# A change to a kernel

A Trainium2 kernel in raw Bass. Each change is traced through the code before it is run; then its result is given, and at the end why.

## The inputs

From the reference program:

~~~python
D_MODEL = 1024
BATCH = 1
SEQ = 512
DEPTH = 2
MIX_WIDTH = D_MODEL
A_HEADS = 4
A_HEAD_DIM = MIX_WIDTH // 2 // A_HEADS
A_WIDTH = A_HEADS * A_HEAD_DIM
B_HEADS = 4
B_HEAD_DIM = MIX_WIDTH // 2 // B_HEADS
B_WIDTH = B_HEADS * B_HEAD_DIM
IN_AB = A_WIDTH + 2 * B_WIDTH
CONV_WIDTH = 31
POOL_WINDOWS = (2, 4, 8, 16)
C_GROUPS = len(POOL_WINDOWS)
C_GROUP_DIM = D_MODEL // C_GROUPS
D_FF = int(math.ceil((8 * D_MODEL / 3) / 256) * 256)
N_EVEN = (DEPTH + 1) // 2
N_ODD = DEPTH // 2
RMS_EPS = 1e-6
LN_EPS = 1e-5
GRID_W = 64
CTX_LEN = 256
N_MIXERS = 2
BLOCK = 128
WINDOW = 128
HEAD_DIM = 64
A_HEADS_2 = D_MODEL // HEAD_DIM
A_KV_HEADS = max(1, A_HEADS_2 // 8)
B_HEADS_2 = D_MODEL // (2 * HEAD_DIM)
D_FF_2 = 4 * D_MODEL
N_MOD = 6
ROPE_BASE = 10000.0
SUBLN_EPS = 1e-5
NEG_INF = -1e30
DEEPNORM_ALPHA = (2 * DEPTH) ** 0.25
DEEPNORM_BETA = (8 * DEPTH) ** -0.25
N_A_LAYERS = (DEPTH + 1) // 2
N_B_LAYERS = DEPTH // 2
_drawn_inputs = setup_inputs
def setup_inputs(seed=0):
    out = dict(first_inputs(seed))
    for name, value in second_inputs(seed + 1).items():
        if name != "x":
            out[name + "_2"] = value
    return out
def setup_inputs(seed=0):
    import zlib
    import numpy as np
    out = dict(_drawn_inputs(seed))
    spreads = {}
    factors = {'conv_b': 3.7,
     'conv_ln_b': 7.282,
     'ctx_2': 3.409,
     'b_ada_2': 3.13,
     'a_wq_2': 5.403,
     'a_wk_2': 5.316,
     'a_sink_2': 8.0,
     'b_lq1_2': 64.0,
     'b_lk1_2': 64.0,
     'b_lq2_2': 8.0,
     'b_lk2_2': 64.0,
     'b_subln_g_2': 8.0}
    for name, (base, spread) in spreads.items():
        noise = np.random.default_rng([zlib.crc32(name.encode()), seed]).standard_normal(out[name].shape)
        drawn = base * np.exp(spread * noise) if base else spread * noise
        out[name] = __import__('jax').numpy.asarray(drawn.astype(out[name].dtype))
    for name, factor in factors.items():
        out[name] = (out[name] * factor).astype(out[name].dtype)
    return out
~~~

## The kernel

This version passes the check below. Parts that the changes do not touch are left out, as marked.

~~~python
import math
from contextlib import ExitStack
import numpy as np
import concourse.bass as bass
import concourse.mybir as mybir
F32 = mybir.dt.float32
F32R = mybir.dt.float32r
BF16 = mybir.dt.bfloat16
ALU = mybir.AluOpType
ACT = mybir.ActivationFunctionType
AX_X = mybir.AxisListType.X
P = 128
D = 1024
KT = D // P
T = 512
C = 256
TT = T + C
BLK = 2048
HALF = BLK // 2
RING = 3
QT = T // P
NTT = TT // P
DH = 64
HEADS_A = 4
TAPS = 31
PADC = TAPS // 2
UP = T + 2 * PADC
EDGE = 8
# ... lines 29 to 45 left out
SUB_OVER = 2.0 ** 48
Q_TILES = [*range(QT, NTT), *range(QT)]
UNITS = [(g, e, n, h) for g in range(2) for e in range(2) for n in Q_TILES for h in range(4)]
N_UNITS = len(UNITS)
LEAD = 3
TAKE_AT = {first + 2 * h: (g, e, h) for first, g, e in ((15, 0, 1), (33, 1, 0), (63, 1, 1)) for h in range(4)}
KEYS_AT = 28
V_FIRST = 2
# ... lines 54 to 62 stand in the diff
B_WOUT = B_WIN + 6
FF_BLOCKS = 5 * FF_IT + 2
B_FF = [B_WOUT + 4, B_WOUT + 4 + FF_BLOCKS + 1]
B_POOL = B_FF[0] + FF_BLOCKS
B_KV = B_FF[1] + FF_BLOCKS
B_WQA = B_KV + 2
B_WOA = B_WQA + 4
ML_BLOCKS = 2 * ML_IT
# ... lines 71 to 74 left out
N_BLOCKS = B_ML1 + ML_BLOCKS
B_ML = [B_ML0, B_ML1]
def is_ada(b):
    for first in B_FF:
        at = b - first
# ... lines 80 to 86 left out
SPLITS = [0]
# ... lines 88 to 90 left out
ADA_GROUP = 32
# ... lines 92 to 101 left out
N_VEC = _n
def build(nc, ins, out):
    ctx = ExitStack()
    with ctx:
# ... lines 106 to 114 left out
        tiles = {n: KT for n in norms}
# ... lines 116 to 133 left out
        for kind, steps in (("ff", FF_IT), ("ml", ML_IT)):
            pair = (kind + "0", kind + "1")
# ... lines 136 to 147 left out
        def sem(name):
            name = shared.get(name, (name, 0))[0]
            if name not in sems:
                sems[name] = ctx.enter_context(nc.semaphore(name))
            return sems[name]
        def when(name, count):
            return sem(name), count + shared.get(name, (name, 0))[1]
        def block_used(b):
            return when("w_used", 2 * b + 2)
        def z_ready(engine, bank):
            if bank in (4, 7):
                engine.wait_ge(*when("w_used", 2 * B_POOL + (1 if bank == 4 else 2)))
            else:
                engine.wait_ge(*when("map_done", 1 if bank in (0, 2, 6) else 2 if bank in (1, 3) else 3))
        X = sb("X", [P, KT, TT])
        Ahi = sb("Ahi", [P, KT, TT], F32R)
        Ahi_at = nc.sbuf_base - 4 * KT * TT
        Alo = sb("Alo", [P, KT, TT], F32R)
        whi = sb("whi", [P, RING, BLK], F32R)
        raw = sb("raw", [P, RING, BLK])
        wlo = nc.alloc_sbuf_tensor_at("wlo", [P, RING, BLK], F32R, offset=nc.sbuf_base - 4 * RING * BLK)
        tmp = sb("tmp", [P, 4, TT])
# ... lines 170 to 173 left out
        vec = sb("vec", [P, N_VEC])
        ident = sb("ident", [P, P])
        ones = sb("ones", [P, P])
        epsr = sb("epsr", [P, 3])
# ... lines 178 to 187 left out
        ARENA = 16128
        arena = sb("arena", [P, ARENA])
        arena_at = nc.sbuf_base - 4 * ARENA
        def carve(at, *shape):
            n = int(np.prod(shape))
            assert at + n <= ARENA, (at, shape)
# ... lines 194 to 199 left out
        hhi = nc.alloc_sbuf_tensor_at("hhi", [P, 3, 2, TT], F32R, offset=arena_at)
        hlo = nc.alloc_sbuf_tensor_at("hlo", [P, 3, 2, TT], F32R, offset=arena_at + 4 * 6 * TT)
        H_END = 12 * TT
        csil, _ = carve(ARENA - KT * ADA_GROUP, KT, ADA_GROUP)
        halves, HALVES_END = carve(H_END, 2, TT)
        dft, at = carve(0, 2, QT, T)
        upad, at = carve(at, 4, UP)
        conv, at = carve(at, 4, T)
        pf, at = carve(at, 4, T)
        zz, at = carve(at, 2, QT * 256)
        csd, at = carve(at, 256)
# ... lines 211 to 216 stand in the diff
        wins, at = carve(HALVES_END, 4, BANDW)
        eye, at = carve(at, BANDW)
        assert at <= HALVES_END + 4 * T
        ending = nc.alloc_sbuf_tensor_at("ending", [P, 2, 4, 2 * P], F32R, offset=arena_at + 4 * HALVES_END)
        arow, at = carve(HALVES_END + 4 * T, 2, 256)
        band = nc.alloc_sbuf_tensor_at("band", [P, 4, BANDW], F32R, offset=arena_at + 4 * at)
        edge = nc.alloc_sbuf_tensor_at("edge", [P, 4, 2, EDGE], F32R, offset=arena_at + 4 * (at + 4 * BANDW))
        icnt, at = carve(at + 4 * BANDW + 8 * EDGE, 4, 2 * EDGE)
        assert at <= ARENA - KT * ADA_GROUP
        O, O_END = carve(0, KT, TT)
        cosq, at = carve(HALVES_END, T)
        sinq, at = carve(at, T)
        masks, base = carve(at, 2, P)
        swapA = halves[:, :, 0:T]
        vT = tmp[:, 1, :]
        kh, kl = (std_r[:, :], Alo[:, 0, :]), (rstd_r[:, :], Alo[:, 1, :])
        probA = [tmp[:, i, 0:641] for i in (2, 3, 0, 1)]
        ptA0, at = carve(O_END, 5, T)
        assert at <= H_END
        kd, at = carve(base, 2, TT)
        vA, at = carve(at, NTT, P)
# ... lines 238 to 247 left out
        aT, at = carve(O_END, NTT, T)
        assert at <= H_END
        vB, at = carve(H_END, NTT, 256)
        assert at == HALVES_END
        q0 = nc.alloc_sbuf_tensor_at("q0", [P, KT, TT], F32R, offset=arena_at)
        at = base - 2 * P
        k012 = nc.alloc_sbuf_tensor_at("k012", [P, 3, TT], F32R, offset=arena_at + 4 * at)
        q1 = nc.alloc_sbuf_tensor_at("q1", [P, KT, 256], F32R, offset=arena_at + 4 * (at + 3 * TT))
        assert at + 3 * TT + KT * 256 <= ARENA
        qB = (q0[:, :, T:TT], q1[:, :, :])
        kB = [[k012[:, 0, :], k012[:, 1, :]], [k012[:, 2, :], rstd_r[:, :]]]
        ps = ctx.enter_context(nc.psum_tensor("ps", [P, 8, 512], F32))
        psf = ps[:, :, :].rearrange("p b n -> p (b n)")
        def turn_at(u):
            return 4 * 512 if u < 7 else 0
        def window(n):
            return (max(0, n - 1), min(QT, n + 2)) if n < QT else (0, 0)
        means, roots, inv = std[:, 0:TT // 4], std[:, 192:192 + TT // 4], std[:, 384:384 + TT // 4]
        def conv_root(h):
# ... lines 267 to 272 stand in the diff
            return [*range(*window(n)), *range(QT, NTT)]
        def scores_at(u, n):
            mid = 2 * (u % 2) * 512 + 512
            return mid if len(keys(n)) == 4 else mid + C - len(keys(n)) * P
        def v(name, i, n=1):
            a = _cols[name][0] + i
            return vec[:, a:a + n]
# ... lines 280 to 283 left out
        def _(sp):
            def load_small(name, dst):
                sp.dma_start(dst, ins[name]).then_inc(sem("small"), 16)
            def load(b, slot, half):
                sp.dma_start(raw[:, slot, half * HALF:(half + 1) * HALF],
                             ins["stream"][b, :, half * HALF:(half + 1) * HALF]).then_inc(sem(f"raw{slot}{half}"), 16)
            for h in range(2):
                sp.dma_start(X[:, 4 * h:4 * h + 4, 0:T], ins["xT"][:, 4 * h:4 * h + 4, :]).then_inc(sem(f"x{h}"), 16)
            sp.dma_start(ident[:, :], ins["ident"]).then_inc(sem("unit"), 16)
            sp.dma_start(vec[:, :], ins["vec"]).then_inc(sem("vec"), 16)
            for b in range(RING):
                for half in range(2):
                    load(b, b, half)
            load_small("csd", csd)
# ... lines 298 to 304 stand in the diff
                        load(RING * i + s, s, half)
            for b in range(N_BLOCKS // RING * RING, N_BLOCKS):
                for half in range(2):
                    sp.wait_ge(*when("w_used", 2 * (b - RING) + half + 1))
                    load(b, b % RING, half)
            for h in range(2):
                sp.wait_ge(*when("l4_res", 4 * h + 4))
                sp.dma_start(out[:, 4 * h:4 * h + 4, :], X[:, 4 * h:4 * h + 4, 0:T]).then_inc(sem("stored"), 16)
            sp.wait_ge(*when("stored", 32))
        @block.gpsimd
        def _(pool):
            def split(s, half, loaded, nth):
                part = slice(half * HALF, (half + 1) * HALF)
                pool.wait_ge(*when(f"raw{s}{half}", loaded))
                pool.sem_inc(sem("w_turn"), 1)
                pool.tensor_scalar(whi[:, s, part], raw[:, s, part], 1.0, 1.0, ALU.mult, ALU.mult).then_inc(sem("w_hi"), 1)
                pool.wait_ge(*when("w_hi", nth))
                pool.tensor_tensor(wlo[:, s, part], raw[:, s, part], whi[:, s, part], ALU.subtract).then_inc(sem("w_split"), 1)
# ... lines 323 to 325 left out
            def split_run(first, end):
                a, z = -(-first // RING), end // RING
                if z - a < 2:
                    for b in range(first, end):
                        split_block(b)
                    return
                for b in range(first, a * RING):
                    split_block(b)
                with pool.Fori(0, z - a) as i:
                    for s in range(RING):
                        split_block(a * RING + s, 2 * RING * i, i)
                for b in range(z * RING, end):
                    split_block(b)
# ... lines 339 to 352 left out
            def band_matrices():
                pool.wait_ge(*when("y_done", HEADS_A))
# ... lines 355 to 360 left out
                pool.tensor_scalar(eye[:, P:2 * P], ident[:, :], 1.0, None, ALU.mult).then_inc(sem("bands"), 1)
# ... lines 362 to 370 left out
                first, last = P - 2 * EDGE, 2 * P + 2 * EDGE
                for g in range(4):
# ... lines 373 to 376 left out
                    pool.tensor_tensor(wins[:, g, first:last], src[:, first - back:last - back],
                                       src[:, first + ahead:last + ahead], ALU.add).then_inc(sem("bands"), 1)
# ... lines 379 to 381 left out
                for g in range(4):
                    pool.wait_ge(*when("bands", 34 + g + 1))
                    pool.tensor_tensor(band[:, g, :], wins[:, g, :], eye, ALU.subtract).then_inc(sem("bands"), 1)
                pool.wait_ge(*when("bands", 42))
                for side in range(2):
                    own = band[:, :, P:3 * P] if side == 0 else band[:, :, 0:2 * P]
                    e0, r0 = (0, EDGE) if side == 0 else (2 * P - EDGE, 0)
                    rest = slice(r0, r0 + 2 * P - EDGE)
# ... lines 390 to 396 stand in the diff
            split_swiglu(1)
            split_run(B_KV, ring_end(B_WOA))
            for u in range(N_UNITS):
                pool.wait_ge(*when("denA", u + 1))
                prob = probA[u % 4][:, 1:1 + len(keys(UNITS[u][2])) * P]
                pool.tensor_scalar(prob, prob, sm[:, u % 8, 2:3], 1.0, ALU.mult, ALU.mult).then_inc(sem("pA"), 1)
            def norm_residual(name, use, cols):
                width = sum(n for _, n in cols)
                pool.wait_ge(*when(f"{name}_kept", 1))
                for i in range(KT + 1):
                    if i < KT:
                        pool.tensor_tensor(X[:, i, 0:width], X[:, i, 0:width], rstd[:, 0:width], ALU.mult).then_inc(sem(f"{name}_y"), 1)
                    if i >= 1:
                        pool.wait_ge(*when(f"{name}_y", i))
                        pool.tensor_scalar(X[:, i - 1, 0:width], X[:, i - 1, 0:width], rg[:, use, i - 1:i], rb[:, use, i - 1:i], ALU.mult,
                                           ALU.add).then_inc(sem(f"{name}_res"), 1)
            split_run(ring_end(B_WOA), ring_end(B_ML0 + 2))
            norm_residual("l1", 1, X_CTX)
            split_run(ring_end(B_ML0 + 2), ring_end(B_QKV + 2))
# ... lines 416 to 420 left out
        def _(pe):
            def product(dst, cols, b, off, rhs, k, kn):
                mm = None
                for w, part in ((whi, 0), (whi, 1), (wlo, 0)):
                    for c, (c0, n) in enumerate(cols):
                        mm = pe.matmul(dst[c], w[:, b % RING, off:off + P], rhs(k, part, c0, n),
                                       start=(k == 0 and w is whi and part == 0), stop=(k == kn - 1 and w is wlo))
                return mm
            def a_rhs(k, part, c0, n):
# ... lines 430 to 432 left out
            def columns(name, blocks, cols, dsts, ready=None):
                for k in range(KT):
                    if ready:
                        pe.wait_ge(*when(ready, k + 1))
                    for n, (ws, at) in enumerate(blocks):
                        if k % 4 == 0:
                            pe.wait_ge(*when("w_split", ws + (k // 4 + 1)))
                        for j in range(2):
                            mm = product(dsts[2 * n + j], cols, at, k * 256 + j * P, a_rhs, k, KT)
                            if j == 0 and k == KT - 1:
                                mm.then_inc(sem(name), 1)
                            if j == 1 and k == 3 and n == 0:
                                mm.then_inc(sem("w_used"), 1)
                            if j == 1 and k == KT - 1:
                                mm.then_inc(sem("w_used"), 2 if n else 1)
# ... lines 448 to 461 left out
            def norm_squares(name, cols):
                for k in range(KT):
                    pe.wait_ge(*when(f"{name}_sq", k + 1))
                    quarters(SQUARES[name], cols, tmp[:, k % 4, :], k).then_inc(sem(f"{name}_sum"), 1)
# ... lines 466 to 475 left out
            def done(mm, name, ends_block):
                mm.then_inc(sem("w_used" if ends_block else name), 2 if ends_block else 1)
            def dense(name, b0, cols, ready, first_two=True):
                slots = 8 // len(cols)
                dst = [[ps[:, (j % slots) * len(cols) + c, 0:n] for c, (_, n) in enumerate(cols)] for j in range(8)]
                blocks = [(SPLITS[b0 + i], b0 + i) for i in range(4)]
                for i in ((0, 2, 3) if ready else range(4)):
# ... lines 483 to 485 left out
                    columns(f"{name}_done", blocks[i:i + 1 + both], cols, dst[2 * i:], ready if both else None)
            pe.wait_ge(*when("setup", 1))
            pe.wait_ge(*when("unit", 16))
            norm_squares("n1", X_ONLY)
            win = [(SPLITS[B_WIN + i], B_WIN + i) for i in range(6)]
            banks = [[ps[:, j, :]] for j in range(8)]
            columns("win_done", win[0:2], X_ONLY, banks[0:4], "n1_out")
            columns("win_done", win[2:3], X_ONLY, banks[4:6])
# ... lines 494 to 500 stand in the diff
                mm = pe.matmul(ps[:, 4 + c, :], csd[:, c * P:(c + 1) * P], fmap, start=True, stop=True)
            mm.then_inc(sem("csm_done"), 1)
            for h in range(HEADS_A):
# ... lines 504 to 577 stand in the diff
                    for g in range(4):
                        k = 4 * half + g
                        mm = pe.matmul(ps[ADA_GROUP * g:ADA_GROUP * (g + 1), 6 + e, 0:256], csil[:, k, :],
                                       raw[:, at % RING, k * 256:(k + 1) * 256], start=(half == 0), stop=(half == 1),
                                       skip_group_check=True)
                    mm.then_inc(sem("w_used"), 1)
            def ada_select(name, pairs):
                pe.wait_ge(*when(f"{name}_arow", 2 * pairs))
# ... lines 586 to 589 left out
            def down_job(name, i, ws, at, m, rhs, cols, slots):
                if m % 4 == 0:
                    pe.wait_ge(*when("w_split", ws + (m // 4 + 1)))
# ... lines 593 to 596 left out
                mm.then_inc(sem("w_used" if m % 4 == 3 else f"{name}_down"), 1)
            def swiglu(f, name, ready):
                B0 = B_FF[f]
                def up(i, at, more, rounds):
                    for part in range(2):
                        ada(at + 2 * part, part, rounds)
                        pe.wait_ge(*when(f"{name}_silu" if part == 0 else f"{name}_mul", 2 * i))
# ... lines 604 to 614 left out
                def step(i, at, s, more=0, rounds=0):
                    pe.wait_ge(*when(f"{name}_ada", i + 1))
                    up(i + 1, at, more, rounds)
                    down(i, at + 4, s, more)
# ... lines 619 to 640 left out
            def pool_turned():
                pe.wait_ge(*when("n3_row", 1))
                pe.matmul(ps[:, 7, 0:QT], std[:, 0:P], ident[:, 0:P:32], start=True, stop=True,
                          skip_group_check=True).then_inc(sem("n3_col"), 1)
# ... lines 645 to 675 left out
                    pool_features(1, (2,)).then_inc(sem("w_used"), 1)
# ... lines 677 to 682 left out
            pool_features(3, (3,)).then_inc(sem("w_used"), 1)
# ... lines 684 to 695 left out
            mm.then_inc(sem("w_used"), 2)
# ... lines 697 to 736 left out
            def window_values(four, part):
# ... lines 738 to 742 left out
                for t in range(len(ks)):
                    if t // 2 == part:
                        heads = ptA[four % 2][:, t, :].rearrange("p (a h q) -> p h a q", a=2, h=2)
# ... lines 746 to 753 left out
            for u in range(N_UNITS + LEAD + 3):
# ... lines 755 to 764 left out
                four, part = divmod(u - LEAD - 4, 4)
# ... lines 766 to 878 left out
        def _(act):
            def copy(dst, src, scale=1.0):
                return act.activation(dst, src, ACT.Copy, scale=scale)
# ... lines 882 to 890 left out
            def norm_std(name, width, eps):
                act.wait_ge(*when(f"{name}_sum", KT))
                act.activation(roots[:, 0:width // 4], ps[:, SQUARES[name], 0:width // 4], ACT.Sqrt, scale=1.0 / D,
                               bias=epsr[:, eps:eps + 1]).then_inc(sem(f"{name}_std"), 1)
            def split_hi(name, src, ready, each, width):
                for k in range(KT):
                    act.wait_ge(*when(ready, each * (k + 1)))
                    copy(Ahi[:, k, 0:width], src(k)).then_inc(sem(f"{name}_hi"), 1)
# ... lines 899 to 905 left out
            def split_hi_modulated(name, use, cols):
                for nth, part in enumerate(PASSES[name]):
                    for k in range(KT):
                        act.wait_ge(*when(f"{name}_m", len(part) * (nth * KT + k + 1)))
                        for c in part:
                            c0, n = cols[c]
                            mm = act.activation(Ahi[:, k, c0:c0 + n], tmp[:, k % 4, c0:c0 + n], ACT.Identity,
                                                bias=s2[:, use, k, c:c + 1])
                        mm.then_inc(sem(f"{name}_hi"), 1)
            def layernorm(name, cols, use):
                width = sum(n for _, n in cols)
                act.wait_ge(*when(f"{name}_part", 1))
                copy(means[:, 0:width // 4], ps[:, PARTS[name], 0:width // 4]).then_inc(sem(f"{name}_parts"), 1)
# ... lines 919 to 923 left out
                for k in range(KT):
                    act.wait_ge(*when(f"{name}_y", k + 1))
                    act.activation(X[:, k, 0:width], X[:, k, 0:width], ACT.Identity,
                                   bias=v("ln2_b", KT + k)).then_inc(sem(f"{name}_res"), 1)
            act.wait_ge(*when("setup", 4))
            rms("n1", "x", 0)
            act.wait_ge(*when("lam", 2))
            act.activation(lamt[:, 2:4], lamt[:, 0:2], ACT.Exp).then_inc(sem("lam"), 1)
            for t, j in enumerate((2, 3, 6, 7)):
                if j % 2:
                    act.wait_ge(*block_used(B_WIN + j // 2))
                else:
                    act.wait_ge(*when("win_done", j // 2 + 1))
                act.activation(tmp[:, t, 0:T], ps[:, j, :], ACT.Sigmoid).then_inc(sem("sig"), 1)
            act.wait_ge(*when("csm_done", 1))
            for c in range(2):
                copy(csm[:, :, c * P:(c + 1) * P], ps[:, 4 + c, :].rearrange("p (h e) -> p h e", h=HEADS_A)).then_inc(sem("csm"), 1)
            for h in range(HEADS_A):
                j = 8 + h
                if j % 2:
# ... lines 944 to 950 stand in the diff
                    act.wait_ge(*when("y_done", h - 1))
                zb = (4 + 2 * (h % 2)) * 512
# ... lines 953 to 983 stand in the diff
                    for e in range(2):
                        act.wait_ge(*block_used(b_a + gap * e))
                        copy(arow[:, e, :], ps[:, 6 + e, 0:256]).then_inc(sem(f"{name}_arow"), 1)
                def step(i, b, slot, first):
                    rows(b, 1 if first else 2)
                    for j in range(2):
                        if j:
                            act.wait_ge(*block_used(b + 2 if first else b + 1))
                        else:
                            act.wait_ge(*when(f"{name}_up", 2 * i + 1))
                        if not first:
                            act.wait_ge(*when(f"{name}_mul", 2 * i + j - 1))
                        act.activation(tmp[:, 2 + j, 0:T], ps[:, j, :], ACT.Silu).then_inc(sem(f"{name}_silu"), 1)
                    for j in range(2):
                        act.wait_ge(*when(f"{name}_mul", 2 * i + j + 1))
                        copy(hhi[:, slot, j, 0:T], tmp[:, j, 0:T]).then_inc(sem(f"{name}_hi"), 1)
                step(0, B0, 0, True)
                with act.Fori(0, FF_IT // 3) as p:
# ... lines 1002 to 1011 left out
            for k in range(KT):
                act.wait_ge(*when("ff0_dfree", 8 * FF_IT + k + 1))
                copy(Ahi[:, k, 0:T], X[:, k, 0:T], v("mix_g", KT + k)).then_inc(sem("n3_hi"), 1)
                if k >= 4:
                    act.wait_ge(*when("n3_sum", k - 3))
                act.activation(tmp[:, k % 4, 0:T], X[:, k, 0:T], ACT.Square).then_inc(sem("n3_sq"), 1)
            act.wait_ge(*when("n3_sum", KT))
            copy(std[:, 0:P], ps[:, 7, 0:P]).then_inc(sem("n3_row"), 1)
            act.wait_ge(*when("n3_col", 1))
            act.activation(sm[:, 0, 0:QT], ps[:, 7, 0:QT], ACT.Sqrt, scale=1.0 / D, bias=epsr[:, 0:1]).then_inc(sem("n3_std"), 1)
# ... lines 1022 to 1027 left out
            for name, dst in (("cosq", cosq), ("sinq", sinq), ("masks", masks.rearrange("p a k -> p (a k)"))):
                act.dma_start(dst, ins[name]).then_inc(sem("tables"), 16)
# ... lines 1030 to 1053 left out
            def take_query(g, e, h):
                half = slice(DH * (h % 2), DH * (h % 2) + DH)
# ... lines 1056 to 1110 left out
            def mlp(l, name, cols):
                B0 = B_ML[l]
                width = sum(n for _, n in cols)
                def step(i, b_u, slot, first):
                    for j in range(2):
                        if j:
                            act.wait_ge(*block_used(b_u))
                        else:
                            act.wait_ge(*when(f"{name}_up", i + 1))
                        if not first:
                            act.wait_ge(*when(f"{name}_mul", 2 * i + j - 1))
                        for c, (c0, n) in enumerate(cols):
                            mm = act.activation(tmp[:, 2 + j, c0:c0 + n], ps[:, j * len(cols) + c, 0:n], ACT.Relu)
                        mm.then_inc(sem(f"{name}_relu"), 1)
                    for j in range(2):
                        act.wait_ge(*when(f"{name}_mul", 2 * i + j + 1))
                        copy(hhi[:, slot, j, 0:width], tmp[:, j, 0:width]).then_inc(sem(f"{name}_hi"), 1)
# ... lines 1128 to 1215 left out
        def _(dve):
            def split_lo(out_sem, hi_sem, k, src, width):
                dve.wait_ge(*when(hi_sem, k + 1))
                dve.tensor_tensor(Alo[:, k, 0:width], src, Ahi[:, k, 0:width], ALU.subtract).then_inc(sem(out_sem), 1)
# ... lines 1220 to 1223 left out
            def scaled(name, k, g, dst, width=T):
# ... lines 1225 to 1246 left out
            def layernorm(name, cols, use):
                width = sum(n for _, n in cols)
                dve.wait_ge(*when(f"{name}_mu", 1))
                for k in range(KT):
                    for c, (c0, n) in enumerate(cols):
                        dve.scalar_tensor_tensor(out=X[:, k, c0:c0 + n], in0=ps[:, MEAN[name] + c, 0:n], scalar=-1.0 / D,
                                                 in1=X[:, k, c0:c0 + n], op0=ALU.mult, op1=ALU.add).then_inc(sem(f"{name}_d"), 1)
# ... lines 1254 to 1265 left out
                for k in range(KT):
                    scaled(name, k, ("ln2_g", KT), X[:, k, 0:width], width).then_inc(sem(f"{name}_y"), 1)
            dve.memset(ones[:, :], 1.0).then_inc(sem("setup"), 1)
            for i, e in enumerate((RMS_EPS, LN_EPS, LN_EPS * SUB_SCALE * SUB_SCALE)):
                dve.memset(epsr[:, i:i + 1], e).then_inc(sem("setup"), 1)
            dve.memset(upad, 0.0).then_inc(sem("upad"), 1)
            dve.memset(csil, 0.0).then_inc(sem("csil"), 1)
            dve.wait_ge(*when("vec", 16))
# ... lines 1274 to 1277 left out
            dve.tensor_reduce(lamt[:, 0:2], products, AX_X, ALU.add).then_inc(sem("lam"), 1)
            rms("n1", ("mix_g", 0))
            dve.wait_ge(*when("lam", 3))
            dve.tensor_tensor(lamt[:, 4:5], lamt[:, 2:3], lamt[:, 3:4], ALU.subtract).then_inc(sem("lam"), 1)
            dve.wait_ge(*when("lam", 4))
            dve.tensor_scalar(lamt[:, 5:6], lamt[:, 4:5], LAM_INIT, -1.0, ALU.add, ALU.mult).then_inc(sem("lam"), 1)
            dve.tensor_scalar(lamt[:, 6:7], v("subln_g", 0), 1.0 - LAM_INIT, SUB_SCALE, ALU.mult, ALU.mult).then_inc(sem("lam"), 1)
            dve.wait_ge(*when("upad", 1))
            w = _cols["conv_w"][0]
            def gated(t):
                dve.wait_ge(*when("sig", t + 1))
                dve.tensor_tensor(upad[:, t, PADC:PADC + T], ps[:, t % 2 + 4 * (t // 2), :], tmp[:, t, 0:T],
                                  ALU.mult).then_inc(sem("u"), 1)
            def taps(pair, done, tap):
# ... lines 1292 to 1309 stand in the diff
                dve.reciprocal(conv_inv(h), conv_root(h)).then_inc(sem("crstd"), 1)
# ... lines 1311 to 1336 stand in the diff
            for h in range(2, 4):
                split_lo("mix_out", "mix_hi", 4 + h, tmp[:, h, 0:T], T)
            dve.wait_ge(*when("unit", 16))
            dve.tensor_reduce(sel[:, :], ident[:, :].rearrange("p (g c) -> p c g", g=P // ADA_GROUP)[:, 0:2, :], AX_X,
                              ALU.add).then_inc(sem("sel"), 1)
            for j in range(8):
                if j % 2:
# ... lines 1344 to 1350 stand in the diff
                def mods(pair):
                    dve.wait_ge(*when(f"{name}_sel", pair + 1))
                    a = _cols["b_ada"][0] + f * 2 * N_MOD * KT
                    dve.tensor_tensor(modT[:, f, bass.ds(4 * pair, 4), :].rearrange("p k s -> p (k s)"), ps[:, 6, 0:8],
                                      vec[:, bass.ds(8 * pair + a, 8)], ALU.add).then_inc(sem(f"{name}_ada"), 1)
                def hidden(i, b_u, j, first=False):
                    if j:
# ... lines 1358 to 1361 left out
                    if not first:
                        dve.wait_ge(*when(f"{name}_h", 2 * i + j - 1))
                    dve.tensor_tensor(tmp[:, j, 0:T], ps[:, 2 + j, :], tmp[:, 2 + j, 0:T], ALU.mult).then_inc(sem(f"{name}_mul"), 1)
                def hidden_lo(i, slot, j):
                    dve.wait_ge(*when(f"{name}_hi", 2 * i + j + 1))
                    dve.tensor_tensor(hlo[:, slot, j, 0:T], tmp[:, j, 0:T], hhi[:, slot, j, 0:T],
                                      ALU.subtract).then_inc(sem(f"{name}_h"), 1)
                def add_down(i, b_d, m):
                    if m % 4 == 3:
                        dve.wait_ge(*when("w_used", 2 * b_d + (m // 4 + 1)))
# ... lines 1372 to 1374 left out
                    dve.tensor_tensor(X[:, m, 0:T], ps[:, 4 + m % 2, :], X[:, m, 0:T], ALU.add).then_inc(sem(f"{name}_dfree"), 1)
                def step(i, b, slot):
                    for j in range(2):
                        hidden(i + 1, b + 3, j)
                    mods(i + 1)
                    for m in range(KT):
                        add_down(i, b + 4, m)
                        if m < 2:
                            hidden_lo(i + 1, slot, m)
# ... lines 1384 to 1474 left out
                dve.scalar_tensor_tensor(out=X[:, k, 0:T], in0=X[:, k, 0:T], scalar=rg[:, 0, k:k + 1], in1=norm_scale("n5", 0, T),
                                         op0=ALU.mult, op1=ALU.mult).then_inc(sem("n5_res"), 1)
# ... lines 1477 to 1493 left out
            def take_query(g, e, h):
                half = slice(DH * (h % 2), DH * (h % 2) + DH)
# ... lines 1496 to 1517 left out
            for u in range(N_UNITS + LEAD + 4):
# ... lines 1519 to 1532 left out
                four, part = divmod(u - LEAD - 7, 4)
# ... lines 1534 to 1721 left out
def stream(a):
    blocks = []
    win = by_inputs(a["w_in_ab"][0])
# ... lines 1725 to 1768 left out
def kernel(**inputs):
# ... lines 1770 to 1779 left out
    ins = {n: nc.dram_tensor(f"in_{n}", x.shape, F32, kind="ExternalInput").ap() for n, x in arrays.items()}
# ... lines 1781 to 1784 left out
~~~

## The check

Each version is built for the chip and then run in the instruction-level simulator with its race detector on. The run must end, and the outputs must be finite and agree with the reference within bounds. A version can fail by a data race, a semaphore race, a deadlock, NaN or inf, wrong values, a read of memory that it has not written, or a refusal by the build. The simulator fills memory that was never written with NaN and refuses most reads of bytes that still belong to an earlier tile.

## Change 1, to the kernel above

~~~diff
--- before.py
+++ after.py
@@ -54,9 +54,16 @@
 TURNED_B = [[], [], [0], [1], [2], [3], [], [4], [5], [6, 7]]
 X_ONLY = [(0, T)]
 X_CTX = [(0, T), (T, C)]
+WOUT_BANK = (6, 7, 4, 5, 0, 1, 2, 3)
+PF_BANK = (0, 1, 6, 7)
+CONV_BANK = 2
+GATES_AT = 14
+LO_AT = {14: 0, 18: 1, 22: 2, 26: 3}
+NORM_AT = {19: "centred", 23: "inverse", 26: "scaled"}
+LAST_LO_AT = 29
 PARTS = {"l1": 0, "l2": 0, "l3": 0, "l4": 0}
 MEAN = {"l1": 2, "l2": 2, "l3": 1, "l4": 1}
-SQUARES = {"n1": 6, "n2": 0, "n4": 0, "n5": 0, "l1": 0, "l2": 0, "l3": 2, "l4": 2}
+SQUARES = {"n1": 6, "n2": 6, "n4": 0, "n5": 0, "l1": 0, "l2": 0, "l3": 2, "l4": 2}
 RSTD = {"n1": 7, "n2": 5, "n4": 5, "n5": 3, "l1": 4, "l2": 4, "l3": 4, "l4": 3}
 PASSES = {"l1": [(0, 1)], "l2": [(0,), (1,)], "l3": [(0,)], "n5": [(0, 1)]}
 B_WIN = 0
@@ -211,6 +218,9 @@
         fmap, at = carve(at, 4 * P)
         csm, at = carve(at, 4, 256)
         assert at <= ARENA - KT * ADA_GROUP
+        w9hi = nc.alloc_sbuf_tensor_at("w9hi", [P, BLK], F32R, offset=arena_at)
+        w9lo = nc.alloc_sbuf_tensor_at("w9lo", [P, BLK], F32R, offset=arena_at + 4 * BLK)
+        assert 2 * BLK <= 2 * QT * T
         zhi = nc.alloc_sbuf_tensor_at("zhi", [P, QT, D], F32R, offset=arena_at)
         zlo = nc.alloc_sbuf_tensor_at("zlo", [P, QT, D], F32R, offset=arena_at + 4 * QT * D)
         assert 2 * QT * D <= H_END
@@ -267,6 +277,8 @@
             return std[:, h % 2 * P:h % 2 * P + P]
         def conv_inv(h):
             return std[:, 2 * P + h % 2 * P:3 * P + h % 2 * P]
+        def norm_bank(h):
+            return 4 + h if h < 2 else h
         def norm_scale(name, c0, n):
             return psf[:, RSTD[name] * 512 + c0:RSTD[name] * 512 + c0 + n]
         def keys(n):
@@ -298,7 +310,20 @@
             load_small("fmap", fmap)
             sp.dma_start(dft.rearrange("p a b c -> p (a b c)"), ins["dft"]).then_inc(sem("dft"), 16)
             sp.dma_start(X[:, :, T:TT], ins["ctxT"]).then_inc(sem("tables"), 16)
-            with sp.Fori(1, N_BLOCKS // RING) as i:
+            last = B_WOUT + 3
+            for b in range(RING, last):
+                for half in range(2):
+                    sp.wait_ge(*when("w_used", 2 * (b - RING) + half + 1))
+                    load(b, b % RING, half)
+            for half in range(2):
+                sp.wait_ge(*when("w_split", SPLITS[B_WOUT] + half + 1))
+                load(last, last % RING, half)
+            for b in range(last + 1, last + RING):
+                for half in range(2):
+                    sp.wait_ge(*when("w_used", 2 * (b - RING) + half + 1))
+                    load(b, b % RING, half)
+            assert (last + RING) % RING == 0
+            with sp.Fori((last + RING) // RING, N_BLOCKS // RING) as i:
                 for s in range(RING):
                     for half in range(2):
                         sp.wait_ge(*when("w_used", 2 * RING * i + (2 * (s - RING) + half + 1)))
@@ -390,7 +415,15 @@
                     pool.tensor_scalar(ending[:, side, :, rest], own[:, :, rest], 1.0, None, ALU.mult).then_inc(sem("bands"), 1)
                     pool.tensor_tensor(ending[:, side, :, e0:e0 + EDGE], own[:, :, e0:e0 + EDGE], edge[:, :, side, :],
                                        ALU.add).then_inc(sem("bands"), 1)
-            split_run(0, B_FF[0])
+            split_run(0, B_WOUT + 3)
+            pool.wait_ge(*when("y_done", HEADS_A))
+            for half in range(2):
+                b = B_WOUT + 3
+                part = slice(half * HALF, (half + 1) * HALF)
+                pool.wait_ge(*when(f"raw{b % RING}{half}", 16 * (b // RING) + 16))
+                pool.tensor_scalar(w9hi[:, part], raw[:, b % RING, part], 1.0, 1.0, ALU.mult, ALU.mult).then_inc(sem("w_hi"), 1)
+                pool.wait_ge(*when("w_hi", SPLITS[b] + half + 1))
+                pool.tensor_tensor(w9lo[:, part], raw[:, b % RING, part], w9hi[:, part], ALU.subtract).then_inc(sem("w_split"), 1)
             band_matrices()
             split_swiglu(0)
             split_block(B_POOL)
@@ -494,7 +527,8 @@
             columns("win_done", win[3:4], X_ONLY, banks[6:8])
             pe.wait_ge(*when("u", 2))
             columns("win_done", win[4:5], X_ONLY, banks[0:2])
-            columns("win_done", win[5:6], X_ONLY, banks[2:4])
+            pe.wait_ge(*when("sig", 4))
+            columns("win_done", win[5:6], X_ONLY, banks[6:8])
             pe.wait_ge(*when("small", 16 * N_SMALL))
             pe.wait_ge(*when("u", 4))
             for c in range(2):
@@ -504,74 +538,79 @@
                 pe.wait_ge(*when("pf", h + 1))
                 if h == 0:
                     pe.wait_ge(*when("csm", 2))
+                elif h == 1:
+                    pe.wait_ge(*when("pf", HEADS_A))
                 else:
-                    if h >= 2:
-                        pe.wait_ge(*when("z", h - 1))
+                    pe.wait_ge(*when("z", h - 1))
                 zb = (4 + 2 * (h % 2)) * 512
                 for t in range(QT):
                     mm = pe.matmul(psf[:, zb + t * 256:zb + (t + 1) * 256], pf[:, h, t * P:(t + 1) * P], csm[:, h, :],
                                    start=True, stop=True)
                 mm.then_inc(sem("z_done"), 1)
-            for h in range(HEADS_A):
+            def fourier(h):
                 pe.wait_ge(*when("z", h + 1))
-                if h == 0:
-                    pe.wait_ge(*when("dft", 16))
+                if h >= 2:
+                    pe.wait_ge(*when("mix_out", h - 1))
                 for t in range(QT):
                     for c in range(2):
-                        mm = pe.matmul(ps[:, h, :], zz[:, h % 2, t * 256 + c * P:t * 256 + (c + 1) * P], dft[:, c, t, :],
+                        mm = pe.matmul(ps[:, h % 2, :], zz[:, h % 2, t * 256 + c * P:t * 256 + (c + 1) * P], dft[:, c, t, :],
                                        start=(t == 0 and c == 0), stop=(t == QT - 1 and c == 1))
                 mm.then_inc(sem("y_done"), 1)
-            def conv_mean(h):
-                pe.wait_ge(*when("conv", h + 1))
-                if h >= 2:
-                    pe.wait_ge(*when("cy", h - 1))
-                pe.matmul(ps[:, 6 + h % 2, :], ones[:, :], conv[:, h, :], start=True, stop=True).then_inc(sem("cmu"), 1)
-            def conv_squares(h):
-                pe.wait_ge(*when("csq", h + 1))
-                for q in range(4):
-                    mm = pe.matmul(ps[32 * q:32 * q + 32, 5, h % 2 * P:h % 2 * P + P], ones[:, 0:32], tmp[:, h, q * P:(q + 1) * P],
-                                   start=True, stop=True, skip_group_check=True)
-                mm.then_inc(sem("cvar"), 1)
-            def conv_spread(h):
-                pe.wait_ge(*when("crstd", h + 1))
-                for q in range(4):
-                    mm = pe.matmul(ps[:, 6 + h % 2, q * P:(q + 1) * P], ident[:, 32 * q:32 * q + 1].to_broadcast([P, P]),
-                                   conv_inv(h), start=True, stop=True, skip_group_check=True)
-                mm.then_inc(sem("cspread"), 1)
-            def wout(j, first, end):
-                for k in range(first, end):
-                    pe.wait_ge(*when("mix_out", k + 1))
-                    if k % 4 == 0 or k == first:
-                        pe.wait_ge(*when("w_split", SPLITS[B_WOUT + j // 2] + k // 4 + 1))
-                    mm = product([ps[:, j, :]], X_ONLY, B_WOUT + j // 2, k * 256 + j % 2 * P, a_rhs, k, KT)
-                if end == KT:
-                    mm.then_inc(sem("w_used" if j % 2 else "wout_done"), 2 if j % 2 else 1)
-            for h in range(2):
-                conv_mean(h)
-            pe.wait_ge(*when("mix_out", 4))
-            wout(0, 0, 4)
-            for h in range(2):
-                conv_squares(h)
-            wout(1, 0, 4)
-            for h in range(2):
-                conv_spread(h)
-            for j in range(2, 5):
-                wout(j, 0, 4)
-            for j in range(5):
-                wout(j, 4, 6)
-            for h in range(2, 4):
-                conv_mean(h)
-            for h in range(2, 4):
-                conv_squares(h)
-            for h in range(2, 4):
-                conv_spread(h)
-            pe.wait_ge(*when("cstd", 4))
-            wout(5, 0, 6)
-            for j in range(6):
-                wout(j, 6, KT)
-            for j in range(6, 8):
-                pe.wait_ge(*when("cy", j - 3))
-                wout(j, 0, KT)
+            def conv_means(heads):
+                for h in heads:
+                    pe.wait_ge(*when("conv", h + 1))
+                    pe.matmul(ps[:, norm_bank(h), :], ones[:, :], conv[:, h, :], start=True, stop=True).then_inc(sem("cmu"), 1)
+            def conv_squares(heads):
+                for h in heads:
+                    pe.wait_ge(*when("csq", h + 1))
+                    for q in range(4):
+                        mm = pe.matmul(ps[32 * q:32 * q + 32, norm_bank(h), 0:P], ones[:, 0:32], tmp[:, h, q * P:(q + 1) * P],
+                                       start=True, stop=True, skip_group_check=True)
+                    mm.then_inc(sem("cvar"), 1)
+            def conv_spread(heads):
+                for h in heads:
+                    pe.wait_ge(*when("crstd", h + 1))
+                    for q in range(4):
+                        mm = pe.matmul(ps[:, norm_bank(h), q * P:(q + 1) * P], ident[:, 32 * q:32 * q + 1].to_broadcast([P, P]),
+                                       conv_inv(h), start=True, stop=True, skip_group_check=True)
+                    mm.then_inc(sem("cspread"), 1)
+            def wout(tiles, first, end):
+                for j in tiles:
+                    b = B_WOUT + j // 2
+                    for k in range(first, end):
+                        pe.wait_ge(*when("mix_out", k + 1))
+                        if k % 4 == 0 or k == first:
+                            pe.wait_ge(*when("w_split", SPLITS[b] + k // 4 + 1))
+                        at = k * 256 + j % 2 * P
+                        hi, lo = (w9hi, w9lo) if j >= 6 else (whi[:, b % RING, :], wlo[:, b % RING, :])
+                        for w, a in ((hi, Ahi), (hi, Alo), (lo, Ahi)):
+                            mm = pe.matmul(ps[:, WOUT_BANK[j], :], w[:, at:at + P], a[:, k, 0:T],
+                                           start=(k == 0 and w is hi and a is Ahi), stop=(k == KT - 1 and w is lo))
+                    if end == KT:
+                        mm.then_inc(sem("w_used" if j % 2 else "wout_done"), 2 if j % 2 else 1)
+            pe.wait_ge(*when("dft", 16))
+            fourier(0)
+            fourier(1)
+            pe.wait_ge(*when("z", 3))
+            conv_means((0, 1))
+            fourier(2)
+            conv_squares((0, 1))
+            fourier(3)
+            conv_spread((0, 1))
+            pe.wait_ge(*when("z", 4))
+            wout((0, 1), 0, 4)
+            pe.wait_ge(*when("cy", 2))
+            wout((2, 3), 0, 4)
+            conv_means((2, 3))
+            wout((0, 1, 2), 4, 6)
+            conv_squares((2, 3))
+            wout((3,), 4, 6)
+            wout((4,), 0, 6)
+            conv_spread((2, 3))
+            wout((5,), 0, 6)
+            pe.wait_ge(*when("cy", 4))
+            wout((6, 7), 0, 6)
+            wout(range(8), 6, KT)
             def ada(at, e, rounds=0):
                 for half in range(2):
                     pe.wait_ge(*when(f"raw{at % RING}{half}", 16 * rounds + (16 * (at // RING) + 16)))
@@ -944,7 +983,7 @@
                     act.wait_ge(*block_used(B_WIN + j // 2))
                 else:
                     act.wait_ge(*when("win_done", j // 2 + 1))
-                copy(pf[:, h, :], ps[:, h, :]).then_inc(sem("pf"), 1)
+                copy(pf[:, h, :], ps[:, PF_BANK[h], :]).then_inc(sem("pf"), 1)
             def fourier_mid(h):
                 act.wait_ge(*when("z_done", h + 1))
                 if h >= 2:
@@ -953,31 +992,39 @@
                 copy(zz[:, h % 2, :], psf[:, zb:zb + 1024]).then_inc(sem("z"), 1)
             def fourier_out(h):
                 act.wait_ge(*when("y_done", h + 1))
-                copy(Ahi[:, h, 0:T], ps[:, h, :]).then_inc(sem("mix_hi"), 1)
+                copy(Ahi[:, h, 0:T], ps[:, h % 2, :]).then_inc(sem("mix_hi"), 1)
+            def conv_squared(heads):
+                for h in heads:
+                    act.wait_ge(*when("cd", h + 1))
+                    act.activation(tmp[:, h, 0:T], conv[:, h, :], ACT.Square).then_inc(sem("csq"), 1)
+            def conv_roots(heads):
+                for h in heads:
+                    act.wait_ge(*when("cvar", h + 1))
+                    act.activation(conv_root(h), ps[:, norm_bank(h), 0:P], ACT.Sqrt, scale=1.0 / P,
+                                   bias=epsr[:, 1:2]).then_inc(sem("cstd"), 1)
+            def conv_out(heads):
+                for h in heads:
+                    act.wait_ge(*when("cy", h + 1))
+                    act.activation(tmp[:, h, 0:T], conv[:, h, :], ACT.Silu, bias=v("conv_ln_b", h)).then_inc(sem("csilu"), 1)
+                for h in heads:
+                    act.wait_ge(*when("csilu", h + 1))
+                    copy(Ahi[:, 4 + h, 0:T], tmp[:, h, 0:T]).then_inc(sem("mix_hi"), 1)
             fourier_mid(0)
             fourier_mid(1)
-            for h in range(2, HEADS_A):
-                fourier_mid(h)
-                fourier_out(h - 2)
+            fourier_mid(2)
+            fourier_out(0)
+            fourier_mid(3)
+            fourier_out(1)
+            conv_squared((0, 1))
             fourier_out(2)
+            conv_roots((0, 1))
             fourier_out(3)
-            for pair in ((0, 1), (2, 3)):
-                for h in pair:
-                    act.wait_ge(*when("cd", h + 1))
-                    act.activation(tmp[:, h, 0:T], conv[:, h, :], ACT.Square).then_inc(sem("csq"), 1)
-                for h in pair:
-                    act.wait_ge(*when("cvar", pair[1] + 1))
-                    act.activation(conv_root(h), ps[:, 5, h % 2 * P:h % 2 * P + P], ACT.Sqrt, scale=1.0 / P,
-                                   bias=epsr[:, 1:2]).then_inc(sem("cstd"), 1)
-                for h in pair:
-                    act.wait_ge(*when("cy", h + 1))
-                    act.activation(tmp[:, h, 0:T], conv[:, h, :], ACT.Silu, bias=v("conv_ln_b", h)).then_inc(sem("csilu"), 1)
-                for h in pair:
-                    act.wait_ge(*when("csilu", h + 1))
-                    copy(Ahi[:, 4 + h, 0:T], tmp[:, h, 0:T]).then_inc(sem("mix_hi"), 1)
-                if pair == (0, 1):
-                    act.wait_ge(*when("csil", 1))
-                    act.activation(csil[:, :, 0:2], v("c", 0, 2 * KT).rearrange("p (k s) -> p k s", s=2), ACT.Silu).then_inc(sem("csil"), 1)
+            conv_out((0, 1))
+            act.wait_ge(*when("csil", 1))
+            act.activation(csil[:, :, 0:2], v("c", 0, 2 * KT).rearrange("p (k s) -> p k s", s=2), ACT.Silu).then_inc(sem("csil"), 1)
+            conv_squared((2, 3))
+            conv_roots((2, 3))
+            conv_out((2, 3))
             def swiglu(f, name):
                 B0 = B_FF[f]
                 def rows(b_a, gap):
@@ -1292,18 +1339,20 @@
                 for n, t in enumerate(pair):
                     at = w + t * TAPS + tap
                     shifted = upad[:, t, tap:tap + T]
+                    sums = ps[:, CONV_BANK + n, :]
                     if tap == 0:
                         dve.wait_ge(*when("u", t + 1))
-                        dve.tensor_scalar(conv[:, t, :], shifted, vec[:, at:at + 1], v("conv_b", t), ALU.mult,
-                                          ALU.add).then_inc(sem("tap"), 1)
+                        if t >= 2:
+                            dve.wait_ge(*when("conv", t - 1))
+                        dve.tensor_scalar(sums, shifted, vec[:, at:at + 1], v("conv_b", t), ALU.mult, ALU.add).then_inc(sem("tap"), 1)
                         continue
                     dve.wait_ge(*when("tap", done + n - 1))
-                    mm = dve.scalar_tensor_tensor(out=conv[:, t, :], in0=shifted, scalar=vec[:, at:at + 1], in1=conv[:, t, :],
-                                                  op0=ALU.mult, op1=ALU.add)
-                    mm.then_inc(sem("conv" if tap == TAPS - 1 else "tap"), 1)
+                    last = tap == TAPS - 1
+                    dve.scalar_tensor_tensor(out=conv[:, t, :] if last else sums, in0=shifted, scalar=vec[:, at:at + 1], in1=sums,
+                                             op0=ALU.mult, op1=ALU.add).then_inc(sem("conv" if last else "tap"), 1)
             def centred(h):
                 dve.wait_ge(*when("cmu", h + 1))
-                dve.scalar_tensor_tensor(out=conv[:, h, :], in0=ps[:, 6 + h % 2, :], scalar=-1.0 / P, in1=conv[:, h, :],
+                dve.scalar_tensor_tensor(out=conv[:, h, :], in0=ps[:, norm_bank(h), :], scalar=-1.0 / P, in1=conv[:, h, :],
                                          op0=ALU.mult, op1=ALU.add).then_inc(sem("cd"), 1)
             def inverse(h):
                 dve.wait_ge(*when("cstd", h + 1))
@@ -1311,26 +1360,27 @@
             def scaled_conv(h):
                 dve.wait_ge(*when("cspread", h + 1))
                 dve.wait_ge(*when("cd", h + 1))
-                dve.scalar_tensor_tensor(out=conv[:, h, :], in0=conv[:, h, :], scalar=v("conv_ln_g", h), in1=ps[:, 6 + h % 2, :],
+                dve.scalar_tensor_tensor(out=conv[:, h, :], in0=conv[:, h, :], scalar=v("conv_ln_g", h), in1=ps[:, norm_bank(h), :],
                                          op0=ALU.mult, op1=ALU.mult).then_inc(sem("cy"), 1)
+            steps = {"centred": centred, "inverse": inverse, "scaled": scaled_conv}
             gated(0)
             gated(1)
             for tap in range(TAPS):
                 taps((0, 1), 2 * tap, tap)
-                if tap == 13:
+                if tap == GATES_AT:
                     gated(2)
                     gated(3)
             for tap in range(TAPS):
                 taps((2, 3), 2 * (TAPS - 1) + 2 * tap, tap)
-                if tap in (9, 13, 18, 22):
-                    h = (9, 13, 18, 22).index(tap)
-                    split_lo("mix_out", "mix_hi", h, ps[:, h, :], T)
-                for at, step in ((23, centred), (25, inverse), (28, scaled_conv)):
-                    if tap == at:
-                        for h in range(2):
-                            step(h)
-            for h in range(2):
-                split_lo("mix_out", "mix_hi", 4 + h, tmp[:, h, 0:T], T)
+                if tap in LO_AT:
+                    h = LO_AT[tap]
+                    split_lo("mix_out", "mix_hi", h, ps[:, h % 2, :], T)
+                if tap in NORM_AT:
+                    for h in range(2):
+                        steps[NORM_AT[tap]](h)
+                if tap == LAST_LO_AT:
+                    for h in range(2):
+                        split_lo("mix_out", "mix_hi", 4 + h, tmp[:, h, 0:T], T)
             for step in (centred, inverse, scaled_conv):
                 for h in range(2, 4):
                     step(h)
@@ -1344,7 +1394,7 @@
                     dve.wait_ge(*block_used(B_WOUT + j // 2))
                 else:
                     dve.wait_ge(*when("wout_done", j // 2 + 1))
-                dve.tensor_tensor(X[:, j, 0:T], ps[:, j, :], X[:, j, 0:T], ALU.add).then_inc(sem("wout_evac"), 1)
+                dve.tensor_tensor(X[:, j, 0:T], ps[:, WOUT_BANK[j], :], X[:, j, 0:T], ALU.add).then_inc(sem("wout_evac"), 1)
             def swiglu(f, name):
                 B0 = B_FF[f]
                 dve.sem_inc(sem(f"{name}_dfree"), 8)
~~~

### Trace

1. Hunks in order.
 - Constants: `WOUT_BANK`, `PF_BANK`, `CONV_BANK`, tap schedules, and `SQUARES["n2"]` from 0 to 6.
 - `w9hi`/`w9lo`: floats 0..4095 of the arena, over `dft`.
 - `norm_bank`: heads 0..3 use banks 4, 5, 2, 3.
 - SP: block 9 (`B_WOUT + 3`) loads on `w_split`; the loop starts at round 4.
 - Pool: blocks 0..8 split as before, block 9 goes into w9.
 - PE: win[5] goes to banks 6,7; Fourier output to banks 0,1; conv statistics and `wout` are rescheduled.
 - ACT: new order and new banks.
 - DVE: tap sums live in PSUM banks 2,3, with a new interleaving and evacuation by `WOUT_BANK`.

2. SP. Blocks 3..8 wait on `w_used` 2(b-3)+half+1, as the old loop did. Block 9 uses slot 0, which held block 6, and waits for `w_split` 12+half+1. Both Pool readers of that raw half have finished by then. Blocks 10 and 11 wait for 15..18. The loop at i=4, s=0 waits for 24-6+1=19, and 12%3=0 satisfies the assert. Does block 12 overwrite `whi` slot 0 too soon? Its load needs 19. The final `wout(range(8), 6, KT)` raises `w_used` to 14, 16, 18, 20, so 19 means that block 6 and w9 have both been used.

3. Pool. `split_run(0, 9)` gives a=0, z=3: three trips, blocks 0..8. Block 9 waits for raw 16*3+16=64, the fourth load of slot 0. The `w_hi` values are 19 and 20 if `SPLITS[9]` is 18, which fits six plus three split blocks. Bytes: `dft` is 2*4*512=4096 floats and w9 is 2*2048, so it fits exactly. `y_done` 4 precedes the write, and MATMULs complete in program order, so every `dft` read is over. Before `y_done` 4 the PE waits on no split of block 9, so no cycle arises. `hhi` reuses these bytes only after `ff0_mul`, which follows the PE's later matmuls.

4. The new block-9 code omits `pool.sem_inc(sem("w_turn"), 1)`. Does anything count it? No printed line waits on `w_turn`. Any waiter would stand in lines left out, so this stays a residual risk.

5. The input projection. win[5] writes banks 6,7 after `sig` 4, so ACT has read both. `PF_BANK` (0,1,6,7) matches. DVE writes bank 2 after `u` 1 and bank 3 after `u` 2. Each follows the sigmoid that read that bank, because `gated` waits for `sig` t+1. The csm product in 4,5 still waits for `u` 4, which comes after tap 14.

6. The z products. h=0 uses banks 4,5 after `csm` 2. h=1 uses 6,7, where pf 2,3 stood, after `pf` 4. h=2 waits for `z` 1 and h=3 for `z` 2. ACT issues all pf copies before `fourier_mid(0)`, so `pf` 4 is reachable.

7. Taps. The first pair, tap 1: n=0 waits for `tap` 1, n=1 for 2. Tap 30 waits for 59 and 60, then increments `conv`. The second pair's tap 0 waits for `conv` 1 and 2, so the last reads of banks 2,3 are over; tap 1 waits for 61 and 62. Operands: `shifted` in SBUF, one PSUM tensor input, fp32 PSUM output. The Trainium skill's PSUM page allows VectorE one PSUM tensor input and 4-byte writes.

8. Fourier by hand. `fourier(0)` and `(1)` fill banks 0,1, whose pf copies preceded. ACT `fourier_mid(2)` waits for `y_done` 1 and raises `z` to 3. PE then puts means 0,1 into banks 4,5, where z of head 2 has been read. `fourier(2)` waits for `mix_out` 1, so DVE's `split_lo` has read bank 0 after ACT's `mix_hi` 1. `fourier(3)` waits for `mix_out` 2, which covers bank 1 likewise. `fourier_mid(3)` waits for `y_done` 2 before reusing zz slot 1.

9. Is there a cycle among the three engines? DVE tap 14 needs `mix_hi` 1, from `fourier_out(0)`. Tap 18 needs `mix_hi` 2. Tap 19 needs `cmu` 2, issued before `fourier(2)`. ACT then squares, PE runs `fourier(2)`, and ACT copies it for tap 22. Tap 23 needs `cstd` 2: PE squares follow `fourier(2)`, ACT roots follow `fourier_out(2)`. Tap 26 first needs `mix_hi` 4, from `fourier(3)`, which waits only for `mix_out` 2 and `z` 4. It then needs `cspread` 2; the PE spread waits for `crstd` from tap 23. Tap 29 needs `mix_hi` 6, from `conv_out((0, 1))`, fed by `cy` 2. The chain advances at each point.

10. Statistics banks. Mean → `cd` (DVE read over) → `csq` → squares in the same bank → `cvar` → ACT root → `cstd` → `crstd` → spread → `cy`. Each reuse is covered by that chain. Heads 2,3 take banks 2,3 after `conv` 3 and 4, when the tap sums there are finished. The second pair's root and inverse slots in `std` follow `crstd` and `cspread` of the first.

11. `wout`. Tiles 0,1 in 6,7 after `z` 4; tiles 2,3 in 4,5 after `cy` 2; tiles 4,5 in 0,1 after the PE has already passed `mix_out` 4; tiles 6,7 in 2,3 after `cy` 4. Each tile holds its own bank, so interleaved groups do not clear one another's bits. `w is hi` compares the same object built once per k, so start fires only at k=0 on the first product. No `first_mm` of another group lands in an open bank: statistics 2,3 use banks 2,3 while at most tiles 0..4 are open.

12. The tail. PE between `conv_means((2, 3))` and `conv_squares((2, 3))` needs `mix_out` 6 from tap 29 and `w_split` up to 16. DVE then does `centred`, ACT squares and roots, PE spreads. `mix_out` 7 and 8 follow `conv_out((2, 3))`. Evacuation 0..7 waits on `wout_done` 1..4 and `w_used` 14..20, matching the PE's increments.

13. `SQUARES["n2"]` = 6. Tile 0 is in bank 6 and is evacuated first, so a square of X[0] implies the bank is free; bank 0 now holds tile 4 and would not do. `RSTD` bank 5 is written after all sums. The ada products also write bank 6+e. If one were issued before ACT's n2 root has read bank 6, it would collide. The first ada call stands in left-out lines; the order norm, spread, then swiglu would close it. This cannot be settled from the print.

14. Weighing. Every printed reuse closes. The riskiest new access is the overlay of `dft` by w9, closed by `pool.wait_ge(*when("y_done", HEADS_A))`. The residual doubts are bank 6 against the first ada and an unseen `w_turn` waiter. The forecast is that the version passes.

Verdict before the run: it passes the check (chance of passing: 82 in 100).

### Result

The version failed with a data race.

~~~text
RaceCondition: Single-core race (core 0)
READ(wlo_49) without proper synchronization with prior op WRITE(raw) that updates raw00 to 64, but this READ only waited on raw00 >= 48. The prior op is SDMA packets on HWDGE queue of SP (qSPDynamicHW) engines 0,1,2,3,4,5,6,7,8,9,10,11,12,13,14,15 (#26 on engine 0).
Prior Instruction I-109 :  SP DMACopy wait:S[w_split]>=13 out=[dt.float32@raw_set:[[6144, 128], [1, 1024]]] in=[dt.float32@in_stream_set+2359296:[[2048, 128], [1, 1024]]] queue=qSPDynamicHW mode=Copy oob_is_err=True cce_op=AluOpType.bypass single_packet=False ant_dge_precooked=True  update:S[raw00]+=16
Current Instruction I-1775 :  PE Matmult out=[dt.float32@ps_set+3072:[[4096, 128], [1, 512]]] in=[dt.float32r@Ahi_set:[[6144, 128], [1, 512]], dt.float32r@wlo_49_set:[[6144, 128], [1, 128]]] start_tensor_calc=False stop_tensor_calc=False tile_size=(128, 128) tile_position=(0, 0) 
~~~

## Trying a fix

The message sets PE's read of `wlo`, output at float 3072 or bank 6, against SP's DMA into slot 0 of `raw`. Its source offset 2359296 is 9*2048*128: block 9, half 0, issued after `w_split` 13. PE is ordered only behind `raw00` 48, block 6's load; the DMA raises it to 64. `wlo` is allocated on the bytes of `raw`, so the split of block 6 leaves its low part exactly where block 9 lands, before `wout((0, 1), 0, 4)` reads it. The added `sp.wait_ge(*when("w_split", ...))` covers only Pool's readers; step 2 missed this alias. Block 9 needs bytes free before `w_used` 14. Landing it where `w9lo` lies, after `y_done` 4, keeps the early split; waiting for `w_used` instead would undo it. The `w_turn` increments that step 4 missed are restored too.

~~~diff
--- before.py
+++ after.py
@@ -221,4 +221,5 @@
         w9hi = nc.alloc_sbuf_tensor_at("w9hi", [P, BLK], F32R, offset=arena_at)
         w9lo = nc.alloc_sbuf_tensor_at("w9lo", [P, BLK], F32R, offset=arena_at + 4 * BLK)
+        w9raw = nc.alloc_sbuf_tensor_at("w9raw", [P, BLK], F32, offset=arena_at + 4 * BLK)
         assert 2 * BLK <= 2 * QT * T
         zhi = nc.alloc_sbuf_tensor_at("zhi", [P, QT, D], F32R, offset=arena_at)
@@ -318,5 +319,7 @@
             for half in range(2):
                 sp.wait_ge(*when("w_split", SPLITS[B_WOUT] + half + 1))
-                load(last, last % RING, half)
+                sp.wait_ge(*when("y_done", HEADS_A))
+                sp.dma_start(w9raw[:, half * HALF:(half + 1) * HALF],
+                             ins["stream"][last, :, half * HALF:(half + 1) * HALF]).then_inc(sem(f"raw{last % RING}{half}"), 16)
             for b in range(last + 1, last + RING):
                 for half in range(2):
@@ -422,7 +425,8 @@
                 part = slice(half * HALF, (half + 1) * HALF)
                 pool.wait_ge(*when(f"raw{b % RING}{half}", 16 * (b // RING) + 16))
-                pool.tensor_scalar(w9hi[:, part], raw[:, b % RING, part], 1.0, 1.0, ALU.mult, ALU.mult).then_inc(sem("w_hi"), 1)
+                pool.sem_inc(sem("w_turn"), 1)
+                pool.tensor_scalar(w9hi[:, part], w9raw[:, part], 1.0, 1.0, ALU.mult, ALU.mult).then_inc(sem("w_hi"), 1)
                 pool.wait_ge(*when("w_hi", SPLITS[b] + half + 1))
-                pool.tensor_tensor(w9lo[:, part], raw[:, b % RING, part], w9hi[:, part], ALU.subtract).then_inc(sem("w_split"), 1)
+                pool.tensor_tensor(w9lo[:, part], w9raw[:, part], w9hi[:, part], ALU.subtract).then_inc(sem("w_split"), 1)
             band_matrices()
             split_swiglu(0)
~~~

Slot 0 now keeps block 6 until block 12, whose load waits for `w_used` 19. `y_done` 4 ends every read of `dft` before the DMA. The kept `w_split` wait orders the `raw00` and `raw01` increments behind Pool's waits for 48, and the counts stay as they were. No space is added. `y_done` 4 needs no later load of SP, so no cycle arises. The main risks are faults the first one hid, such as bank 6 against the first ada product, and left-out waiters. Chance of passing: 76 in 100.

The patched version passed the check.

The pass confirms the repair: the patch cures the fault, though it was not run on a chip. The load of block 9 gives up its overlap with the Fourier products until `y_done` 4. "The `w_turn` increments that step 4 missed" is false: step 4 names the omission. No printed line waits on `w_turn`, and no run tested those increments alone, so their need is unproven. "Waiting for `w_used` instead would undo it" understates the matter: `wout((6, 7), 0, 6)` waits for block 9's split before `wout(range(8), 6, KT)` raises `w_used` past 12, so a load of block 9 that waited for `w_used` 13 would deadlock.

## Why change 1 failed

The deciding rule is the code's address overlap: after Pool's in-place subtract, a slot's bytes live on as `wlo` until the PE's last read. Before the change, SP's loop waited for `w_used` 18-6+1=13, and `wout` tile 1 jumps that count from 12 to 14 after its last read of block 6. The overwrite is real, so a chip could multiply by raw block 9 bytes (not run).

The trace in hindsight. Step 2 stopped short: "Both Pool readers of that raw half have finished by then" is true, but it does not free the slot. The step counted readers under the name `raw` and took the end of the split for the end of the slot's use. Replacing a `w_used` wait with a `w_split` wait should have prompted the question of who reads the slot after the split.

Step 2's arithmetic for block 12 is right, but it guards `wlo` against block 12 only. Step 14's "Every printed reuse closes" is false, and it ranked the `dft` overlay riskiest although `y_done` closes it. Of the two residual doubts, step 13's concerns code that the patched version keeps, the same `SQUARES["n2"]`, and it passed the check. Step 4's stays open: the patched version adds the `w_turn` increments, so its pass does not show whether a waiter counts them.

To carry over. When a load's wait moves from a consumer's semaphore to the splitter's, check every tensor placed by `alloc_sbuf_tensor_at` over the destination bytes, and list the readers of each alias before calling the slot free.
